# A change to a kernel

A Trainium2 kernel in Tile. Each change is traced through the code before it is run; then its result is given, and at the end why.

## The inputs

From the reference program:

~~~python
D_MODEL = 1024
BATCH = 1
SEQ = 1024
DEPTH = 2
GRID_W = 64
CTX_LEN = 256
N_MOD = 6
EPS = 1e-6
ROPE_THETA = 10000.0
BLOCK = 128
CONV_DIM = 512
MLA_HEADS = 8
MLA_Q_LORA = 256
MLA_KV_LORA = 128
MLA_NOPE = 64
MLA_ROPE = 32
MLA_V = 64
SWA_HEADS = 16
SWA_KV_HEADS = 4
SWA_HEAD_DIM = 64
WINDOW = 128
N_EXPERTS = 16
EC_CAPACITY = 2
D_FF_EXPERT = 1024
AB_SPLITS = [CONV_DIM, 2 * CONV_DIM, 3 * CONV_DIM, 3 * CONV_DIM + MLA_Q_LORA, 3 * CONV_DIM + MLA_Q_LORA + MLA_KV_LORA]
AB_IN = 3 * CONV_DIM + MLA_Q_LORA + MLA_KV_LORA + MLA_ROPE
AB_OUT = CONV_DIM + MLA_HEADS * MLA_V
SWA_QKV = (SWA_HEADS + 2 * SWA_KV_HEADS) * SWA_HEAD_DIM
N_EVEN = (DEPTH + 1) // 2
N_ODD = DEPTH // 2
kernel_name = "hybrid_dit_conv_mla_swa_ecmoe"
_drawn_inputs = setup_inputs
def setup_inputs(seed: int = 0) -> dict:
    key = jax.random.key(seed)
    ks = jax.random.split(key, 32)
    nrm = jax.random.normal
    D, F, E = D_MODEL, D_FF_EXPERT, N_EXPERTS
    f32 = jnp.float32
    return {
        "x": nrm(ks[0], (BATCH, SEQ, D), f32),
        "c": nrm(ks[1], (BATCH, D), f32),
        "ctx": nrm(ks[2], (BATCH, CTX_LEN, D), f32),
        "c_ctx": nrm(ks[3], (D,), f32),
        "mod_w": nrm(ks[4], (DEPTH, D, N_MOD * D), f32) * (0.5 * D ** -0.5),
        "mod_b": nrm(ks[5], (DEPTH, N_MOD * D), f32) * 0.01,
        "norm1_g": 1.0 + 0.01 * nrm(ks[6], (DEPTH, D), f32),
        "norm2_g": 1.0 + 0.01 * nrm(ks[7], (DEPTH, D), f32),
        "ab_w_in": nrm(ks[8], (N_EVEN, D, AB_IN), f32) * D ** -0.5,
        "conv_w": nrm(ks[9], (N_EVEN, 3, CONV_DIM), f32) * 3 ** -0.5,
        "conv_b": nrm(ks[10], (N_EVEN, CONV_DIM), f32) * 0.01,
        "mla_q_norm_g": 1.0 + 0.01 * nrm(ks[11], (N_EVEN, MLA_Q_LORA), f32),
        "mla_w_uq": nrm(ks[12], (N_EVEN, MLA_Q_LORA, MLA_HEADS * (MLA_NOPE + MLA_ROPE)), f32) * MLA_Q_LORA ** -0.5,
        "mla_kv_norm_g": 1.0 + 0.01 * nrm(ks[13], (N_EVEN, MLA_KV_LORA), f32),
        "mla_w_ukv": nrm(ks[14], (N_EVEN, MLA_KV_LORA, MLA_HEADS * (MLA_NOPE + MLA_V)), f32) * MLA_KV_LORA ** -0.5,
        "ab_w_out": nrm(ks[15], (N_EVEN, AB_OUT, D), f32) * AB_OUT ** -0.5,
        "swa_w_qkv": nrm(ks[16], (N_ODD, D, SWA_QKV), f32) * D ** -0.5,
        "swa_sink": nrm(ks[17], (N_ODD, SWA_HEADS), f32) * 0.5,
        "swa_w_out": nrm(ks[18], (N_ODD, SWA_HEADS * SWA_HEAD_DIM, D), f32) * (SWA_HEADS * SWA_HEAD_DIM) ** -0.5,
        "router_w": nrm(ks[19], (DEPTH, D, E), f32) * D ** -0.5,
        "exp_w_gate": nrm(ks[20], (DEPTH, E, D, F), f32) * D ** -0.5,
        "exp_w_up": nrm(ks[21], (DEPTH, E, D, F), f32) * D ** -0.5,
        "exp_w_down": nrm(ks[22], (DEPTH, E, F, D), f32) * F ** -0.5,
        "final_g": 1.0 + 0.01 * nrm(ks[23], (D,), f32),
    }
def setup_inputs(seed=0):
    import zlib
    import numpy as np
    out = dict(_drawn_inputs(seed))
    spreads = {}
    factors = {'ctx': 8.452,
     'mod_b': 4.027,
     'norm1_g': 22.716,
     'norm2_g': 64.0,
     'conv_b': 200.0,
     'mla_q_norm_g': 200.0,
     'mla_w_uq': 10.469,
     'mla_kv_norm_g': 200.0,
     'swa_sink': 8.0,
     'final_g': 200.0,
     'c_ctx': 3.152,
     'mla_w_ukv': 3.641,
     'swa_w_qkv': 2.741,
     'swa_w_out': 2.749}
    for name, (base, spread) in spreads.items():
        noise = np.random.default_rng([zlib.crc32(name.encode()), seed]).standard_normal(out[name].shape)
        drawn = base * np.exp(spread * noise) if base else spread * noise
        out[name] = __import__('jax').numpy.asarray(drawn.astype(out[name].dtype))
    for name, factor in factors.items():
        out[name] = (out[name] * factor).astype(out[name].dtype)
    return out
~~~

## The kernel

This version passes the check below. Parts that the changes do not touch are left out, as marked.

~~~python
import numpy as np
from contextlib import ExitStack, contextmanager
import concourse.bass as bass
from concourse import mybir
from concourse._compat import with_exitstack
from concourse.masks import make_identity
F32 = mybir.dt.float32
QUEUES = {mybir.EngineType.PE, mybir.EngineType.Activation, mybir.EngineType.DVE, mybir.EngineType.Pool, mybir.EngineType.SP}
F32R = mybir.dt.float32r
BF16 = mybir.dt.bfloat16
I32 = mybir.dt.int32
U32 = mybir.dt.uint32
AF = mybir.ActivationFunctionType
ALU = mybir.AluOpType
AX = mybir.AxisListType
# ... lines 16 to 20 left out
NT = NX + NC
TC = NC // 128
TX = NX // 128
TT = NT // 128
E = 16
# ... lines 26 to 34 left out
MLA_ORDER = [
    ("sum0", 1), ("T18", 2), ("S0a", 0), ("ob", 3), ("S0b", 0), ("eM1", 1), ("fin", 3), ("M", 0),
# ... lines 37 to 56 left out
def hybrid_block_kernel(ctx, tc, A, out, dbg=None, upto=99):
# ... lines 58 to 60 left out
    def sbuf(name, side=None):
        return tc.tile_pool(name=name, bufs=1, side=side, reuse_waits="tile")
    const = ctx.enter_context(sbuf("const"))
    dram = ctx.enter_context(tc.tile_pool(name="dram", bufs=1, space=DRAM))
    cur = {}
    @contextmanager
    def psum(name, **tags):
        with tc.tile_pool(name=name, bufs=1, space=PSUM, reuse_waits="tile") as p:
            old = dict(cur)
            cur.clear()
            cur.update(p=p, tags=tags)
            yield
            cur.clear()
            cur.update(old)
    def bank(tag, name):
        bufs, banks = cur["tags"][tag]
# ... lines 77 to 82 stand in the diff
    act.copy(identb, ident)
    rp = ctx.enter_context(sbuf("route"))
    router = {}
    modr = dram.tile([2, 2, 6 * D], F32, name="modr")
    yTd = dram.tile([8, 128, NT], F32, name="yTd")
# ... lines 88 to 97 left out
    def hilo(hi, lo, src):
        act.copy(hi, src)
# ... lines 100 to 134 left out
    def columns(c, rows, scratch, tag):
        n = len(rows) * 8
        for i, r in enumerate(rows):
            sp.dma_start(scratch[i * 8:i * 8 + 8, :], r.rearrange("(k p) -> k p", p=128))
        p = bank(tag, "pcol")
        pe.transpose(p[:, :n], scratch[:n, :], ident[:n, :n])
        act.copy(c, p[:, :n].rearrange("p (r k) -> p r k", k=8))
    class Ring:
        def __init__(self, raws):
            self.raws, self.turn = list(raws), 0
        def more(self, raws):
            self.raws, self.turn = list(raws) + self.raws[self.turn:] + self.raws[:self.turn], 0
        def less(self, pool_):
            self.raws = [r for r in self.raws[self.turn:] + self.raws[:self.turn] if r[0] is not pool_]
            self.turn = 0
        def tile(self, shape, dtype=F32):
            p, bufs = self.raws[self.turn]
            self.turn = (self.turn + 1) % len(self.raws)
            return p.tile(shape, dtype, tag="raw", bufs=bufs, name="raw")
    class Ahead:
        def __init__(self):
            self.st = ExitStack()
            self.pool = self.st.enter_context(sbuf("pre0"))
# ... lines 158 to 162 left out
        def load(self):
            self.raw = [self.read(ring.tile([128, 2, D]), c) for c in range(3)]
            self.first = [ring.tile([128, 2, D], F32R) for _ in range(2)]
# ... lines 166 to 174 left out
    def modulation(cs, l, part, pool_):
        pm = bank("C", "pm")
        for k in range(8):
# ... lines 178 to 182 left out
            w = ring.tile([128, 2048])
# ... lines 184 to 195 left out
    def steps(gen, n):
        for _ in range(n):
            next(gen, None)
    def transposes8(src, n=8):
        outs = []
        for b in range(0, n, 4):
            p = bank("B", "ptr")
# ... lines 203 to 206 left out
    def layer0_conv(hp, wp, cp):
        hT = [[hp.tile([128, 8, 256], F32R, name=f"hT{g}_{i}") for i in range(2)] for g in range(5)]
        csil = hp.tile([128, 16], F32, name="csil")
# ... lines 210 to 213 left out
        cs = hp.tile([128, 8, 2, 16], F32, name="cs")
        dve.tensor_copy(cs, csil.rearrange("p (k s) -> p k s", s=2).unsqueeze(3).to_broadcast([128, 8, 2, 16]))
        cols = hp.tile([128, 2, 2, 8], F32, name="cols0")
        ngc = hp.tile([128, 8], F32, name="ngc")
        class Group:
            def __init__(self, g):
                self.g, self.s, self.p = g, 1 if g == 0 else 0, {}
            def load(self):
                self.x = ring.tile([128, 2, D])
                sp.dma_start(self.x, A["xin"][self.g * 256:(self.g + 1) * 256, :].rearrange("(t p) n -> p t n", p=128))
            def norm(self):
                ss = cp.tile([128, 2], F32, tag="ssx", bufs=2, name="ssx")
                for i in range(2):
                    junk = cp.tile([128, D], F32, tag="junk", bufs=1, name="junk")
                    act.activation(junk, self.x[:, i], AF.Square, accum_out=ss[:, i:i + 1])
                r = rstd(cp, ss, 2, D, "rx")
                self.dg = cp.tile([128, 2, 128], F32, tag="dg", bufs=2, name="dg")
                for i in range(2):
                    dve.tensor_scalar(self.dg[:, i], ident, r[:, i:i + 1], None, op0=ALU.mult)
            def T(self, b, tag="B"):
                p = self.p[b] = bank(tag, "pxn")
                for k in range(2):
                    for i in range(2):
                        f = slice((b * 2 + k) * 128, (b * 2 + k + 1) * 128)
                        pe.matmul(p[:, k * 256 + i * 128:k * 256 + i * 128 + 128], self.x[:, i, f], self.dg[:, i],
                                  start=True, stop=True)
            def parts(self, b):
                for i in range(2):
                    k = b * 2 + i
                    p = self.p[b][:, i * 256:(i + 1) * 256]
                    hi, lo = hT[self.g][0][:, k], hT[self.g][1][:, k]
                    sc, sh = cols[:, self.s, 1, k:k + 1], cols[:, self.s, 0, k:k + 1]
                    act.activation(hi, p, AF.Identity, scale=sc, bias=sh)
                    h = cp.tile([128, 256], F32, tag="h", bufs=2, name="h")
                    dve.tensor_scalar(h, p, sc, sh, op0=ALU.mult, op1=ALU.add)
                    (pool if i else dve).tensor_sub(lo, h, hi.bitcast(F32))
        class Chunk:
            def __init__(self, c0, n):
                self.c0, self.n, self.raw, self.wh, self.wl = c0, n, [], [], []
            def load(self, i):
                raw = ring.tile([128, 4, self.n])
# ... lines 255 to 263 left out
        groups = [Group(g) for g in range(5)]
        first = modulation(cs, 0, 0, wp)
        groups[0].load()
        steps(first, 1)
        groups[0].norm()
        steps(first, 2)
        chunks[0].load(0)
        groups[0].T(0, "A")
        groups[0].T(1, "A")
        steps(first, 2)
        chunks[0].parts()
        chunks[0].parts()
        groups[0].T(2, "A")
        groups[0].T(3, "A")
        steps(first, 3)
        chunks[0].load(1)
        groups[1].load()
        pc = bank("B", "pcol")
        pe.transpose(pc[:, :8], ngr, ident[:8, :8])
        act.copy(ngc, pc[:, :8])
# ... lines 284 to 287 left out
        pc = bank("B", "pcol")
# ... lines 289 to 298 left out
        groups[0].parts(0)
        groups[0].parts(1)
        chunks[0].parts()
        chunks[0].parts()
        groups[0].parts(2)
        groups[0].parts(3)
        groups[1].norm()
        cw = cp.tile([128, 4, 4], F32, name="cw")
        sp.dma_start(cw, A["convp"])
        for g in range(2, 5):
            groups[g].load()
        rest = modulations(cs, [(0, 1), (0, 2), (1, 0), (1, 1), (1, 2)], wp)
        turn = [0]
        for j in range(4):
# ... lines 313 to 315 left out
            y = cp.tile([128, NT], F32, tag="y", bufs=1, name="y")
            for c in (0, NC + 1, NC + 2, NT + 3):
                dve.memset(z[:, c:c + 1], 0.0)
            def proj(f, g):
                p = bank("A", "pc")[:, :256]
# ... lines 321 to 329 stand in the diff
                yy = y[:, yo:yo + n]
                dve.tensor_scalar(yy, z[:, zo - 1:zo - 1 + n], cw[:, j, 0:1], None, op0=ALU.mult)
                dve.scalar_tensor_tensor(yy, z[:, zo:zo + n], cw[:, j, 1:2], yy, op0=ALU.mult, op1=ALU.add)
                dve.scalar_tensor_tensor(yy, z[:, zo + 1:zo + 1 + n], cw[:, j, 2:3], yy, op0=ALU.mult, op1=ALU.add)
            def gate(g, p):
                sl = slice(g * 256, (g + 1) * 256)
                dve.scalar_tensor_tensor(y[:, sl], y[:, sl], cw[:, j, 3:4], p, op0=ALU.add, op1=ALU.mult)
            for g in range(5):
                sl = slice(g * 256, (g + 1) * 256)
                nxt = groups[g + 1] if j == 0 and g < 4 else None
                z0 = 1 if g == 0 else 3 + g * 256
                def ahead(bs):
                    if nxt:
                        for b in bs:
# ... lines 344 to 360 stand in the diff
                    chunks[j + 1].load(1)
                    chunks[j + 1].parts()
                    chunks[j + 1].parts()
            taps(NC + 3, NC, NX)
            for g in range(1, 4):
# ... lines 366 to 374 left out
        return hT, chunks[4], rest
    def latents(lp, hT, w, rest, kvT, kT, latT):
        glat = lp.tile([128, 384], F32, name="glat")
        load_bcast(glat[:, :256], A["mla_q_norm_g"], 0, 256)
        load_bcast(glat[:, 256:], A["mla_kv_norm_g"], 0, 128)
        rc, rsn = [lp.tile([128, TX, 32], F32, name=n) for n in ("rc", "rsn")]
        for i, t in enumerate((rc, rsn)):
            sp.dma_start(t, A["rope32"][i].rearrange("(t p) c -> p t c", p=128))
        class Latent:
            def __init__(self, g):
                self.g = g
                self.ss = lp.tile([128, 4], F32, tag="ssl", bufs=2, name="ssl")
                self.p, self.q, self.lat = {}, {}, {}
            def M(self, i):
                p = self.p[i] = bank("A", "pl")[:, :416]
                for k in range(8):
                    mm3(p, hT[self.g][0][:, k, i * 128:i * 128 + 128], hT[self.g][1][:, k, i * 128:i * 128 + 128],
                        w.wh[k], w.wl[k], k == 0, k == 7)
            def sq(self, i):
                junk = lp.tile([128, 256], F32, tag="junk", bufs=1, name="junkl")
                act.activation(junk, self.p[i][:, :256], AF.Square, accum_out=self.ss[:, 2 * i:2 * i + 1])
                act.activation(junk[:, :128], self.p[i][:, 256:384], AF.Square, accum_out=self.ss[:, 2 * i + 1:2 * i + 2],
                               scale=float(np.sqrt(2.0)))
            def norm(self):
                r = rstd(lp, self.ss, 4, 256, "rl")
                for i in range(2):
                    t, p = self.g * 2 + i, self.p[i]
                    lat = self.lat[i] = lp.tile([128, 416], F32, tag="lat", bufs=4, name="lat")
                    kr = lat[:, 384:416]
                    if t < TC:
                        act.copy(kr, p[:, 384:416])
                    else:
                        t2 = lp.tile([128, 2, 32], F32, tag="krt", bufs=2, name="krt")
                        kv_ = p[:, 384:416].rearrange("p (a b q) -> p a b q", a=2, b=2)
                        sv = rsn[:, t - TC, :].rearrange("p (a b q) -> p a b q", a=2, b=2)
                        tv = t2[:, 1, :].rearrange("p (a b q) -> p a b q", a=2, b=2)
                        dve.tensor_tensor(t2[:, 0, :], p[:, 384:416], rc[:, t - TC, :], op=ALU.mult)
                        dve.tensor_tensor(tv[:, :, 0, :], kv_[:, :, 1, :], sv[:, :, 0, :], op=ALU.mult)
                        dve.tensor_tensor(tv[:, :, 1, :], kv_[:, :, 0, :], sv[:, :, 1, :], op=ALU.mult)
                        dve.tensor_add(kr, t2[:, 0, :], t2[:, 1, :])
                    dve.scalar_tensor_tensor(lat[:, :256], p[:, :256], r[:, 2 * i:2 * i + 1], glat[:, :256], op0=ALU.mult, op1=ALU.mult)
                    dve.scalar_tensor_tensor(lat[:, 256:384], p[:, 256:384], r[:, 2 * i + 1:2 * i + 2], glat[:, 256:],
                                             op0=ALU.mult, op1=ALU.mult)
            def T(self, i):
                q, lat = bank("B", "plt"), self.lat[i]
                for b in range(3):
                    pe.transpose(q[:, b * 128:(b + 1) * 128], lat[:, b * 128:(b + 1) * 128], ident)
                pe.transpose(q[:96, 384:512], lat[:, 320:416], ident)
                t = self.g * 2 + i
                ts = slice(t * 128, (t + 1) * 128)
                hilo(latT[0][:, :, ts], latT[1][:, :, ts], q[:, :256].rearrange("p (k t) -> p k t", t=128))
# ... lines 426 to 454 stand in the diff
                ring.less(rx)
            r_ = rs.enter_context(sbuf("l0r", side="right"))
            kvT = [r_.tile([128, NT], F32R, name=f"kvT{i}") for i in range(2)]
# ... lines 458 to 465 stand in the diff
        with sbuf("l0a") as ap_, sbuf("l0t") as tp:
            V = [ap_.tile([128, 8, 2, 64], F32R, name=f"V{t}") for t in range(TT)]
            wk = [ap_.tile([128, 512], F32R, name=f"wk{i}") for i in range(2)]
            kT.append([ap_.tile([96, NT], F32R, name=f"kT1_{i}") for i in range(2)])
            qT = {}
            class Head:
                def K(self, h, j, tag="O"):
                    kh, kl = kT[h % 2]
# ... lines 474 to 477 left out
                    if j in (0, 2, 4):
# ... lines 479 to 481 left out
                        mm3(o, wk[0][:, h * 64:(h + 1) * 64], wk[1][:, h * 64:(h + 1) * 64],
                            kvT[0][:, c0:c0 + n], kvT[1][:, c0:c0 + n], True, True)
                        self.ops.append((kh[:64, c0:c0 + n], kl[:64, c0:c0 + n], o))
                    if j in (1, 3, 4):
                        t0 = {1: 0, 3: 4, 4: 8}[j]
                        n = min(4, TT - t0)
# ... lines 488 to 491 left out
                        self.ops.append((qT[h][0][:, ts], qT[h][1][:, ts], p[:96, o0:o0 + n * 128]))
                def Khi(self):
                    for hi, lo, src in self.ops:
                        act.copy(hi, src)
                def Klo(self):
# ... lines 497 to 514 stand in the diff
                    qtok += [q2[:, 0], q2[:, 1]]
                sc = float(np.float32(96.0) ** np.float32(-0.5))
                def values(t):
                    ts = slice(t * 128, (t + 1) * 128)
                    p = bank("A", "pv")
                    mm3(p, kvT[0][:, ts], kvT[1][:, ts], wv[0], wv[1], True, True)
                    pv = p.rearrange("p (h d) -> p h d", d=64)
                    hilo(V[t][:, :, 0, :], V[t][:, :, 1, :], pv)
                def queries(t):
                    ts = slice(t * 128, (t + 1) * 128)
                    qt = qtok[t]
                    for c in range(2):
                        p = bank("A", "pq")[:, :384]
                        for k in range(2):
                            mm3(p, latT[0][:, k, ts], latT[1][:, k, ts],
                                wq[0][:, k, c * 384:(c + 1) * 384], wq[1][:, k, c * 384:(c + 1) * 384], k == 0, k == 1)
                        act.activation(qt[:, c * 4:(c + 1) * 4, :], p.rearrange("p (h d) -> p h d", d=96), AF.Copy, scale=sc)
                    if t >= TC:
                        t1 = qp.tile([128, 8, 32], F32, tag="t1", bufs=2, name="t1")
                        t2 = qp.tile([128, 8, 32], F32, tag="t2", bufs=2, name="t2")
# ... lines 535 to 538 left out
                        dve.tensor_tensor(t1, rot, rc[:, t - TC, :].unsqueeze(1).to_broadcast([128, 8, 32]), op=ALU.mult)
                        for b in range(2):
                            dve.tensor_tensor(t5[:, :, :, b, :], r5[:, :, :, 1 - b, :],
                                              s4[:, :, b, :].unsqueeze(1).to_broadcast([128, 8, 2, 8]), op=ALU.mult)
                        dve.tensor_add(rot, t1, t2)
                def head0(j):
# ... lines 545 to 558 stand in the diff
                head0(4)
            if "q0" in dbg:
                for t in range(TT):
                    pool.dma_start(dbg["q0"][t * 128:(t + 1) * 128], qtok[t])
            rq.close()
# ... lines 564 to 566 left out
            with sbuf("l0b") as bp, psum("l0s", S=(2, 2), M=(1, 1), T=(2, 1), O=(1, 1)):
                class Pair:
# ... lines 569 to 575 left out
                    def scores(self, o, u, c0, n):
                        t = self.g * 2 + u
                        qh, ql = qT[self.h]
                        kh, kl = kT[self.h % 2]
                        mm3(o, qh[:, t * 128:(t + 1) * 128], ql[:, t * 128:(t + 1) * 128],
                            kh[:, c0:c0 + n], kl[:, c0:c0 + n], True, True)
                    def M(self):
                        self.Mb = bank("M", "pm")
                        for u in range(2):
                            self.scores(self.Mb[:, u * 256:u * 256 + 256], u, self.nk - 256, 256)
                    def mxM(self):
                        dve.tensor_reduce(self.mxm, self.Mb.rearrange("p (u k) -> p u k", u=2), axis=AX.X, op=ALU.max, negate=True)
# ... lines 588 to 593 left out
                    def mx(self, u):
                        if self.g:
                            nm = self.sm[u][:, 2:3]
                            dve.tensor_reduce(nm, self.Sb[u], axis=AX.X, op=ALU.max, negate=True)
# ... lines 598 to 615 left out
                    def T(self, u, c):
                        if self.PT is None:
                            self.PT = [bp.tile([128, 10, 256], F32R, tag=f"pt{i}", bufs=2, name=f"pt{i}") for i in range(2)]
                        b0 = int(c)
                        n = min(4, self.nb - b0)
                        if n <= 0:
                            return
                        p = bank("T", "ppt")
                        for j in range(n):
                            pe.transpose(p[:, j * 128:(j + 1) * 128], self.P[u][:, (b0 + j) * 128:(b0 + j + 1) * 128], ident)
                        us = slice(u * 128, (u + 1) * 128)
                        self.last[u, c] = (self.PT[0][:, b0:b0 + n, us], self.PT[1][:, b0:b0 + n, us],
                                           p[:, :n * 128].rearrange("p (b q) -> p b q", q=128))
                    def hi(self, u, c):
                        if (u, c) in self.last:
                            hi, lo, pv = self.last[u, c]
                            act.copy(hi, pv)
# ... lines 633 to 636 left out
                    def N(self):
                        self.po = bank("O", "po")
                        for u in range(2):
                            pe.transpose(self.po[:64, 256 + u * 128:256 + (u + 1) * 128],
                                         self.sm[u][:, 0:1].to_broadcast([128, 64]), ident)
# ... lines 642 to 647 left out
                    def ob(self):
                        self.obt = bp.tile([64, 256], F32, tag="ob", bufs=2, name="ob")
                        act.copy(self.obt, self.po[64:128, :256])
                    def fin(self):
                        oo = bp.tile([64, 256], F32, tag="oo", bufs=2, name="oo")
                        dve.tensor_add(oo, self.po[:64, :256], self.obt)
                        dve.tensor_tensor(oo, oo, self.po[:64, 256:512], op=ALU.mult)
                        h, g = self.h, self.g
                        sp.dma_start(yTd[4 + h // 2, (h % 2) * 64:(h % 2) * 64 + 64, g * 256:(g + 1) * 256], oo)
# ... lines 657 to 663 stand in the diff
                        hn, hj = step // 5 + 1, step % 5
                        if step == 35:
                            pre.load()
                        if step == 40:
                            pre.load_y()
# ... lines 669 to 680 left out
        return pre
    class Weights:
        def __init__(self, l, ring, split):
            self.ring, self.split = ring, split
            self.more, self.less, self.tile = ring.more, ring.less, ring.tile
            self.raw, self.ready = [], []
            self.todo = []
            for e in range(E):
# ... lines 689 to 700 left out
        def parts(self, raw, eng=None):
            wh, wl = [self.split.tile(list(raw.shape), F32R, tag=t, bufs=4, name=t) for t in ("wh", "wl")]
            act.copy(wh, raw)
# ... lines 704 to 714 left out
    class OutWeights:
        def __init__(self, name, w_dram, bufs):
            self.st = ExitStack()
            self.pool = self.st.enter_context(sbuf(name))
# ... lines 719 to 755 left out
    class OutTile:
# ... lines 757 to 767 left out
        def hi(self):
            act.copy(self.yh, self.yT)
        def lo(self):
            dve.tensor_sub(self.yl, self.yT, self.yh.bitcast(F32))
        def M(self, n, ks):
            o, ns = self.o, slice(n * 512, (n + 1) * 512)
            if 0 in ks:
                self.pp[n] = bank("A", "pw")
            for k in ks:
                for a, b in ((self.yh, o.wl), (self.yh, o.wh), (self.yl, o.wh)):
                    pe.matmul(self.pp[n], a[:, k], b[k // 2][:, k % 2, ns], start=(k == 0 and b is o.wl),
                              stop=(k == 7 and a is self.yl))
                    yield
# ... lines 781 to 789 left out
        def sq(self, n):
            act.activation(self.pp[n], self.x[:, n * 512:(n + 1) * 512], AF.Square, accum_out=self.ss[:, n:n + 1])
        def norm(self):
            ss = self.wp.tile([128, 1], F32, tag="nss", bufs=2, name="nss")
            dve.tensor_add(ss, self.ss[:, 0:1], self.ss[:, 1:2])
            rstd(self.wp, ss, 1, D, "n", self.o.rr[self.s][:, self.i:self.i + 1])
# ... lines 796 to 803 left out
        def T(self, b):
            self.pt[b] = bank("B", "pxT")
            for j in range(4):
                pe.transpose(self.pt[b][:, j * 128:(j + 1) * 128], self.x[:, (b * 4 + j) * 128:(b * 4 + j + 1) * 128], ident)
        def copy(self, b):
            if b == 0:
                self.xT = self.wp.tile([128, 8, 128], F32, tag="xT", bufs=1, name="xT")
            act.copy(self.xT[:, b * 4:b * 4 + 4, :], self.pt[b].rearrange("p (k t) -> p k t", t=128))
        def R(self):
            lg = self.o.lg
            if self.s not in lg:
                lg[self.s] = bank("C", "lg")
            c0 = self.i * E
            for k in range(8):
                pe.matmul(lg[self.s][:, c0:c0 + E], self.xT[:, k], router[self.o.l, self.s][0][:, k], start=k == 0, stop=k == 7)
    def mixer_out(l, w_out, res_x, res_c, h2x_, acc_x_, routed, W):
        with sbuf("ow") as wp, psum("owp", A=(4, 1), B=(2, 1), C=(2, 1)), tc.manual_schedule(engines=QUEUES):
            o = Out(l, w_out, res_x, res_c, h2x_, acc_x_, W, wp)
            tiles = [OutTile(o, t) for t in list(range(TC, TT)) + ([0, 1] if l == 0 else [])]
# ... lines 823 to 840 left out
            def steps(j):
# ... lines 842 to 844 left out
                if y:
                    y.xn(1)
                    y.keep()
                    y.sq(1)
# ... lines 849 to 852 left out
                m0, m1 = x.M(0, range(8)), x.M(1, range(8))
                if j == 0:
                    for k in range(0, 8, 2):
                        yield from x.M(0, range(k, k + 2))
                        yield from x.M(1, range(k, k + 2))
                    x.xn(0)
                    x.sq(0)
                    z.hi()
                    z.lo()
                    x.T(0)
                    x.copy(0)
# ... lines 864 to 867 left out
                y.T(1)
                if not y.s:
                    y.norm()
                y.copy(1)
# ... lines 872 to 884 left out
                x.sq(0)
# ... lines 886 to 888 left out
                x.T(0)
                x.copy(0)
# ... lines 891 to 900 left out
            def last(y):
                y.xn(1)
                y.keep()
                y.sq(1)
                y.T(1)
                if not y.s:
                    y.norm()
                y.copy(1)
# ... lines 909 to 914 left out
            for j in range(8):
                run(steps(j))
                if j == 1:
                    W.load(W.first)
            if l == 0:
                rest = steps(8)
                take(rest, 15)
                def more():
                    yield from rest
                    yield from steps(9)
                    yield from last(tiles[9])
            else:
                rest = last(tiles[7])
                next(rest)
                def more():
                    yield from rest
# ... lines 931 to 939 left out
            if l == 0:
                W.convert(1, pool)
                for y in tiles[8:]:
                    y.norm()
# ... lines 944 to 959 left out
    def load_routers(tag, l, ss, scratch):
        rw = scratch[:, 0].rearrange("p (k e) -> p k e", e=E)
        sp.dma_start(rw, A["router_w"][l].rearrange("(k p) e -> p k e", p=128))
        for i, s in enumerate(ss):
            c = scratch[:, 1 + 2 * i, :24].rearrange("p (r k) -> p r k", k=8)
            columns(c, [mod_row(l, s, 4), A["norm2_g"][l], mod_row(l, s, 3)], scratch[:, 2 + 2 * i], tag)
# ... lines 966 to 976 stand in the diff
        lv = lg[:, :nt * E].rearrange("p (t e) -> p t e", e=E)
        m = wp.tile([128, nt], F32, tag=f"rm{s}", name="rm")
        aff = (rp if s else wp).tile(W, F32, tag=f"raff{s}", name="raff")
        dve.tensor_tensor(aff, lv, rr[:, :nt].unsqueeze(2).to_broadcast(W), op=ALU.mult)
        yield
        dve.tensor_tensor(aff, aff, router[l, s][1].unsqueeze(1).to_broadcast(W), op=ALU.add)
        yield
        dve.reduce_max(m, aff, axis=AX.X)
        yield
        dve.tensor_tensor(aff, aff, m.unsqueeze(2).to_broadcast(W), op=ALU.subtract)
        act.activation(aff, aff, AF.Exp)
        yield
        dve.reduce_sum(m, aff, axis=AX.X)
# ... lines 990 to 992 left out
        dve.tensor_tensor(aff, aff, m.unsqueeze(2).to_broadcast(W), op=ALU.mult)
        yield
        return aff
    def route_ctx(wp, aff):
        cap = 2 * NC // E
        work = [wp.tile([E, NC], F32, tag="cwork", bufs=2, name="work") for i in range(2)]
        p = bank("B", "paf")
        for j in range(TC):
            pe.transpose(p[:E, j * 128:(j + 1) * 128], aff[:, j, :], ident)
        act.copy(work[0], p[:E, :NC])
        val = wp.tile([E, cap], F32, name="cval")
        ids = wp.tile([E, cap], U32, name="cids")
# ... lines 1005 to 1011 left out
        idf = wp.tile([E, cap], F32, name="cidf")
        dve.tensor_copy(idf, ids)
        p = bank("B", "pidx")
        gi = rp.tile([128, E], I32, tag="cgi", name="cgi")
        gv = rp.tile([128, E], F32, tag="cgv", name="cgv")
        gg = rp.tile([128, 4], I32, tag="cgg", name="cgg")
        for j in range(4):
            js = slice(32 * j, 32 * j + 32)
            pe.matmul(p[js, :E], idf, ident[:E, :E], start=True, stop=True)
            pe.matmul(p[js, E:2 * E], val, ident[:E, :E], start=True, stop=True)
        for j in range(4):
            js = slice(32 * j, 32 * j + 32)
            dve.tensor_scalar(gi[js, :], p[js, :E], 4.0, float(j), op0=ALU.mult, op1=ALU.add)
            dve.tensor_copy(gg[js, :], p[js, j:E:4])
        dve.tensor_copy(gv, p[:, E:2 * E])
        return gi, gv, gg
    def route_x(wp, lg, rr, l, tk, routed):
        aff = yield from softmax_experts(wp, lg, rr, TX, l, 0)
        p = bank("B", "paf")
        pe.transpose(p[:, :128], aff.rearrange("p t e -> p (t e)"), ident)
        work = [wp.tile([128, 128], F32, tag="rwork", bufs=2, name="work") for _ in range(2)]
        act.copy(work[0], p[:, :128])
# ... lines 1034 to 1046 left out
        act.copy(pair[:, :, 0], val)
# ... lines 1048 to 1053 left out
        while n > 16:
            n //= 2
            b = wp.tile([max(n, 32), 128], F32, tag="rb", bufs=2, name="rb")
# ... lines 1057 to 1077 left out
        tau = wp.tile([E, 1], F32, name="tau")
        dve.tensor_reduce(tau, c, axis=AX.X, op=ALU.min)
        yield
        p = bank("B", "ptau")
        pe.transpose(p[:, :E], tau.to_broadcast([E, 128]), ident[:E, :E])
        tm = wp.tile([128, E], F32, name="tm")
        sc = wp.tile([128, 6], F32, name="rsc")
        tc_, g, q, x1, cn = [sc[:, i:i + 1] for i in range(5)]
        dve.tensor_tensor(tm, p[:, :E], tk[:, 384:400], op=ALU.mult)
        yield
        dve.reduce_sum(tc_, tm, axis=AX.X)
        yield
        cm = wp.tile([128, 128], F32, tag="rb", bufs=2, name="rcm")
# ... lines 1091 to 1094 left out
        p = bank("B", "pcn")
# ... lines 1096 to 1103 left out
        p = bank("B", "poff")
        pe.matmul(p[:, :256], cn.to_broadcast([128, 128]), tk[:, 128:384], start=True, stop=True)
        ind = wp.tile([128, 112], F32, tag="rb", bufs=2, name="rind")
# ... lines 1107 to 1110 left out
        dve.reduce_sum(tm, ind.rearrange("p (t e) -> p e t", e=E), axis=AX.X)
        yield
        flat = rp.tile([128, E], I32, tag="flat", name="flat")
        dve.tensor_tensor(flat, tk[:, 400:416], tm, op=ALU.subtract)
        yield
        def look_up(e):
            gp = rp.tile([128, 2], F32, tag="gp", bufs=4, name="gp")
            pool.indirect_dma_start(out=gp, out_offset=None, in_=lists[l],
                                    in_offset=bass.IndirectOffsetOnAxis(ap=flat[:, e:e + 1], axis=0))
# ... lines 1120 to 1149 left out
    def moe(l, h2x_, acc_x_, routed, W, gates2, extra, last, early=None, then=None):
        gi, gv = {}, {}
        with sbuf("moe") as mp, psum("mop", A=(4, 1), B=(2, 1), C=(2, 1)):
# ... lines 1153 to 1279 left out
    def layer1_mixer(st1, last, load_qkv, w_qkv, cols, x_first):
        with sbuf("l1w") as wp, psum("l1p", A=(4, 1), B=(2, 1), C=(2, 1)):
# ... lines 1282 to 1291 left out
            class Tile:
# ... lines 1293 to 1321 left out
                def sq(self):
                    self.xr = wp.tile([128, D], F32, tag="xr", bufs=2, name="xr")
                    self.ss = wp.tile([128, 1], F32, tag="ss", bufs=3, name="ss")
                    act.activation(self.xr, self.xt, AF.Square, accum_out=self.ss)
                def norm(self):
                    r = rstd(wp, self.ss, 1, D, "r")
                    act.activation(self.xr, self.xt, AF.Copy, scale=r[:, 0:1])
                def T(self):
                    self.pt = transposes8(self.xr)
                    self.hh = wp.tile([128, 8, 128], F32R, tag="hh", bufs=2, name="hh")
                    self.hl = wp.tile([128, 8, 128], F32R, tag="hl", bufs=2, name="hl")
# ... lines 1333 to 1342 left out
                def M(self, steps, *cols_):
                    if 0 in steps:
                        for c in cols_:
                            self.pp[c] = bank("A", "pqkv")
                    for k in steps:
                        for c in cols_:
                            cc = slice(c * 512, (c + 1) * 512)
                            mm3(self.pp[c], self.hh[:, k], self.hl[:, k], wh[k][:, cc], wl[k][:, cc], k == 0, k == 7)
# ... lines 1351 to 1381 left out
            with tc.manual_schedule(engines=QUEUES):
# ... lines 1383 to 1411 left out
                for j in range(TT):
                    x = tiles[j]
                    x1_, x2 = tiles[j + 1:j + 2], tiles[j + 2:j + 3]
                    def turn():
# ... lines 1416 to 1433 left out
                    for y in x2:
                        y.add()
                        y.sq()
                        y.norm()
                    x.kv()
                    if not x.s:
                        if j:
                            x.M(range(8), 0)
                        if j in (1, 8):
                            turn()
                        x.q(0)
                        if j:
                            x.M(range(8), 1)
# ... lines 1447 to 1449 left out
        pre = OutWeights("pre1", A["swa_w_out"], 4)
        with sbuf("l1a") as ap_, sbuf("l1k", side="right") as kp, psum("l1s", S=(2, 2), B=(2, 1), O=(1, 1), R=(1, 1)):
            kT = [ap_.tile([128, 4, NT], F32R, name=f"k1T{i}") for i in range(2)]
            V = []
            for t in range(TT):
# ... lines 1455 to 1464 left out
                for i in range(2):
                    p = bank("B", "pkt")
# ... lines 1467 to 1469 left out
                    (act.copy if i else dve.tensor_copy)(kT[i][:, :, ts], p.rearrange("p (h t) -> p h t", t=128))
# ... lines 1471 to 1473 left out
            act.copy(mkb, mk)
# ... lines 1475 to 1479 left out
            def q_block(i):
# ... lines 1481 to 1483 left out
                (pool.tensor_copy if i else act.copy)(qq[:, :, 0, :], qt)
                (pool if i else dve).tensor_sub(qq[:, :, 1, :], qt, qq[:, :, 0, :].bitcast(F32))
                yTs[i] = ap_.tile([128, 8, 128], F32, tag="yT", bufs=2, name="yT1")
            class Unit:
# ... lines 1488 to 1497 left out
                def Q(self):
                    self.qp = bank("B", "pqT")
                    for j in range(4):
                        pe.transpose(self.qp[:, j * 128:(j + 1) * 128].bitcast(F32R),
                                     qqs[self.i][:, self.kv * 4 + j].rearrange("p i d -> p (i d)"), identr)
                def Qh(self):
                    self.qT = ap_.tile([128, 4, 128], F32R, tag="qT", bufs=2, name="qT1")
                    act.copy(self.qT, self.qp.rearrange("p (h t) -> p h t", t=128))
                def S(self, h):
# ... lines 1507 to 1510 left out
                    for n in range(2):
                        pe.matmul(pc, q, kT[1 - n][:, kv, :NC], start=n == 0, stop=n == 1)
                    for n in range(2):
                        pe.matmul(pl, q, kT[1 - n][:, kv, l0:l0 + nl], start=n == 0, stop=False)
# ... lines 1515 to 1517 left out
                def mx(self, h):
                    hd = self.kv * 4 + h
                    nm = self.nm[:, h:h + 1]
                    dve.tensor_reduce(nm, self.Sb[h][:, NC:NC + self.nk], axis=AX.X, op=ALU.max, negate=True)
# ... lines 1522 to 1526 left out
                def T(self, h):
                    p = bank("B", "ppt1")
                    for j in range(4):
                        pe.transpose(p[:, j * 128:(j + 1) * 128], self.P[h][:, j * 128:(j + 1) * 128], ident)
                    if self.PT is None:
                        self.PT = [ap_.tile([128, 5, 4, 128], F32R, tag=f"pt{n}", bufs=2, name="pt1") for n in range(2)]
                    self.last["i", h] = [t[:, 0:4, h, :] for t in self.PT] + [p.rearrange("p (b q) -> p b q", q=128)]
                def V(self, h):
                    if self.nb == 5:
                        p = bank("B", "ppv1")
# ... lines 1537 to 1539 left out
                def hi(self, h, k="i"):
                    if (k, h) in self.last:
                        hi, lo, src = self.last[k, h]
                        act.copy(hi, src)
# ... lines 1544 to 1558 left out
                def N(self):
                    self.pr = bank("R", "pr1")
                    for h in range(4):
                        pe.transpose(self.pr[:64, h * 128:(h + 1) * 128], self.sm[:, h:h + 1].to_broadcast([128, 64]), ident)
# ... lines 1563 to 1571 left out
                def ob(self):
                    self.o1 = ap_.tile([64, 512], F32, tag="ob", bufs=2, name="ob1")
                    act.copy(self.o1, self.po[64:128, :])
                def ot(self):
                    self.o2 = ap_.tile([64, 512], F32, tag="ot", bufs=2, name="ot1")
                    act.copy(self.o2, self.po[:64, :])
# ... lines 1578 to 1590 left out
            with tc.manual_schedule():
                q_block(0)
                for step in range(len(units) + depth):
                    if step == 2:
                        pre.load(4)
# ... lines 1596 to 1602 left out
                            run_token(p, name)
        if "att1" in dbg:
            for j in range(8):
                pool.dma_start(dbg["att1"][j], yTd[j, :, NC:])
        return pre
# ... lines 1608 to 1614 stand in the diff
        split = st.enter_context(sbuf("split0", side="right"))
        W = Weights(0, ring, split)
        W.first = 3
        gates2 = load_gates2(0, split)
        routed = {}
        mixer_out(0, pre, lambda t: A["xin"][NC + t * 128:NC + (t + 1) * 128, :],
                  lambda t: A["xin"][t * 128:(t + 1) * 128, :], h2x, acc_x, routed, W)
        pre.close()
        if upto < 5:
            return
        last = Last(st1.enter_context(sbuf("last0")))
        w_qkv = []
        cols = last.pool.tile([128, 5, 8], F32, name="cols")
        def early():
            scratch = W.tile([128, 16, 128])
            columns(cols, [mod_row(1, 0, 0), mod_row(1, 1, 0), mod_row(1, 0, 1), mod_row(1, 1, 1), A["norm1_g"][1]],
                    scratch[:, 15], "B")
            for s in range(2):
                dve.scalar_tensor_tensor(cols[:, 2 + s], cols[:, 2 + s], 1.0, cols[:, 4], op0=ALU.add, op1=ALU.mult)
            load_routers("B", 1, (0,), scratch)
        def load_qkv():
            raw = ring.tile([128, 1536])
# ... lines 1637 to 1640 left out
        def ahead():
            raw = ring.tile([128, 2, D])
            tc.keep_in_program_order(sp.dma_start(raw, acc_x[0:256, :].rearrange("(t p) n -> p t n", p=128)))
            x_first.update({TC + i: raw[:, i] for i in range(2)})
            for _ in range(4):
                load_qkv()
        moe(0, h2x, acc_x, routed, W, gates2, 2, last, early, ahead)
    if upto < 5.5:
        return
    pre = layer1_mixer(st1, last, load_qkv, w_qkv, cols, x_first)
    if upto < 7:
        return
    with ExitStack() as st:
        ring = st.enter_context(sbuf("ring1", side="right"))
        W = Weights(1, Ring([(ring, 3)] * 3 + [(pre.pool, 4)] * 4), ring)
        W.first = 7
        gates2 = load_gates2(1, ring)
        routed = {}
        mixer_out(1, pre, lambda t: x1[t * 128:(t + 1) * 128, :], None, h2x1, acc_x1, routed, W)
        with sbuf("fin") as fp:
            last = Last(fp)
            moe(1, h2x1, acc_x1, routed, W, gates2, 2, last)
            with psum("finp", F=(8, 1)):
# ... lines 1664 to 1688 left out
    pre.close()
def _tables(dim):
# ... lines 1691 to 1697 left out
    c = np.concatenate([np.cos(ar), np.cos(ar), np.cos(ac), np.cos(ac)], axis=1)
    s = np.concatenate([-np.sin(ar), np.sin(ar), -np.sin(ac), np.sin(ac)], axis=1)
    return np.stack([c, s]).astype(f32)
def _layout(i):
    f = {}
    f["xin"] = np.concatenate([i["ctx"][0], i["x"][0]], axis=0)
    f["cvec"] = np.stack([i["c"][0].reshape(8, 128).T, i["c_ctx"].reshape(8, 128).T], axis=2).reshape(128, 16)
# ... lines 1705 to 1709 left out
    f["convp"] = np.concatenate([i["conv_w"][0], i["conv_b"]], axis=0).reshape(4, 4, 128).transpose(2, 1, 0)
# ... lines 1711 to 1715 left out
    f["w_qkv"] = np.concatenate([i["swa_w_qkv"][0][:, :1024], i["swa_w_qkv"][0][:, 1024:]], axis=1)
# ... lines 1717 to 1727 left out
    t, e, e16 = te // E, te % E, np.arange(E)
    same = e[:, None] == e[None, :]
    f["route"] = np.concatenate([same, same & (t[:, None] < t[None, :]), same & (t[:, None] == t[None, :] - 1),
                                 e[:, None] == e16[None, :], e16[None, :] * 128 + te[:, None],
                                 te[:, None], t[:, None] * 128], axis=1).astype(np.float32)
    return {k: np.ascontiguousarray(v) for k, v in f.items()}
def kernel(**inputs):
# ... lines 1735 to 1738 left out
    arrays, A = {}, {}
    for name, a in _layout({k: np.asarray(v) for k, v in inputs.items()}).items():
        arrays[f"in_{name}_dram"] = a
        A[name] = nc.dram_tensor(f"in_{name}_dram", a.shape, mybir.dt.from_np(a.dtype), kind="ExternalInput").ap()
# ... lines 1743 to 1747 left out
~~~

## The check

Each version is built for the chip and then run in the instruction-level simulator with its race detector on. The run must end, and the outputs must be finite and agree with the reference within bounds. A version can fail by a data race, a semaphore race, a deadlock, NaN or inf, wrong values, a read of memory that it has not written, or a refusal by the build. The simulator fills memory that was never written with NaN and refuses most reads of bytes that still belong to an earlier tile. Tile gives a tile its slot at its first write; tiles of one tag take their slots in the order in which the code first writes them, while other ready work may be reordered; a deadlock over slots is found when the kernel is built.

## Change 1, to the kernel above

~~~diff
--- before.py
+++ after.py
@@ -77,6 +77,8 @@
         return cur["p"].tile([128, 512 * banks], F32, tag=tag, bufs=bufs, name=name)
     ident = const.tile([128, 128], F32, name="ident")
     make_identity(nc, ident)
+    ones = const.tile([128, 1], F32, name="ones")
+    dve.memset(ones, 1.0)
     identr = const.tile([128, 128], F32R, name="identr")
     act.copy(identr, ident)
     identb = const.tile([128, 128], BF16, name="identb")
@@ -321,9 +323,9 @@
                 for k in range(8):
                     mm3(p, w.wh[k][:, f * 128:(f + 1) * 128], w.wl[k][:, f * 128:(f + 1) * 128],
                         hT[g][0][:, k, :], hT[g][1][:, k, :], k == 0, k == 7)
-                if j:
+                if j or g > 1:
                     turn[0] += 1
-                    if turn[0] % 3:
+                    if turn[0] % 4:
                         next(rest, None)
                 return p
             def taps(zo, yo, n):
@@ -344,17 +346,23 @@
                             nxt.T(b)
                         for b in bs:
                             nxt.parts(b)
+                if g:
+                    ahead((0, 1))
                 act.copy(gcs[:, sl], proj(1, g))
+                if g:
+                    ahead((2, 3))
                 p = proj(2, g)
-                ahead((0, 1))
+                if not g:
+                    ahead((0, 1))
                 dve.tensor_tensor(z[:, z0:z0 + 256], p, gcs[:, sl], op=ALU.mult)
-                if g == 0:
+                if not g:
                     p = proj(0, 0)
+                    ahead((2, 3))
+                if j == 0 and g < 3:
+                    groups[g + 2].norm()
+                if not g:
                     taps(1, 0, NC)
                     gate(0, p)
-                ahead((2, 3))
-                if j == 0 and g < 3:
-                    groups[g + 2].norm()
                 if g == 1:
                     chunks[j + 1].load(0)
                 if g == 3:
@@ -426,29 +434,27 @@
                 hilo(kvT[0][:, ts], kvT[1][:, ts], q[:, 256:384])
                 hilo(kT[0][64:96, ts], kT[1][64:96, ts], q[64:96, 384:512])
         lats = [Latent(g) for g in range(5)]
-        for g in range(6):
-            x, y = lats[g] if g < 5 else None, lats[g - 1] if g else None
+        for g in range(5):
+            x, y = lats[g], lats[g - 1] if g else None
+            if g == 2:
+                load_routers("B", 0, (0, 1), scratch)
             for i in range(2):
-                if x:
-                    x.M(i)
-                    x.sq(i)
+                x.M(i)
+                x.sq(i)
                 if y:
                     y.T(i)
-            if x:
+            if g < 4:
                 x.norm()
-                steps(rest, 2)
-            if g == 1:
-                load_routers("B", 0, (0, 1), ring.tile([128, 16, 128]))
-            if g == 3:
+            if g == 0:
                 steps(rest, 99)
+                scratch = ring.tile([128, 16, 128])
                 raws = ring.tile([128, 2, 768]), ring.tile([128, 1024])
                 sp.dma_start(raws[0], A["mla_w_uq"].rearrange("(k p) c -> p k c", p=128))
                 sp.dma_start(raws[1], A["w_ukv"])
-        return raws
+        return raws, lats[4]
     def layer0_mixer():
         rs = ExitStack()
-        with psum("l0p", A=(4, 1), B=(2, 1), C=(2, 1)), tc.manual_schedule(engines=QUEUES), \
-                sbuf("l0h") as hp, sbuf("l0w") as wp:
+        with psum("l0p", A=(4, 1), B=(2, 1), C=(2, 1)), sbuf("l0h") as hp, sbuf("l0w") as wp:
             with sbuf("l0c") as cp, sbuf("rawx", side="right") as rx:
                 ring.more([(rx, 3)] * 3)
                 hT, chunk, rest = layer0_conv(hp, wp, cp)
@@ -458,8 +464,8 @@
             kT = [[r_.tile([96, NT], F32R, name=f"kT0_{i}") for i in range(2)]]
             rq = ExitStack()
             latT = [rq.enter_context(sbuf(f"l0n{i}", side="right")).tile([128, 2, NT], F32R, name=f"latT{i}") for i in range(2)]
-            with sbuf("l0l") as lp:
-                raws = latents(lp, hT, chunk, rest, kvT, kT[0], latT)
+            lp = rq.enter_context(sbuf("l0l", side="right"))
+            raws, tail = latents(lp, hT, chunk, rest, kvT, kT[0], latT)
         raw1 = st1.enter_context(sbuf("raw1"))
         ring.more([(raw1, 2)] * 2)
         pre = Ahead()
@@ -497,18 +503,17 @@
                     for hi, lo, src in self.ops:
                         dve.tensor_sub(lo, src, hi.bitcast(F32))
             hd = Head()
-            with sbuf("l0q") as qp, psum("l0v", A=(5, 1), B=(2, 1)), tc.manual_schedule(engines=QUEUES):
+            with sbuf("l0q") as qp, psum("l0v", A=(4, 1), B=(2, 1), C=(2, 1)):
                 rawq, rawk = raws
                 wv = [qp.tile([128, 512], F32R, name=f"wv{i}") for i in range(2)]
                 wq = [qp.tile([128, 2, 768], F32R, name=f"wq{i}") for i in range(2)]
                 hilo(wv[0], wv[1], rawk[:, 512:])
+                tail.norm()
                 hilo(wk[0], wk[1], rawk[:, :512])
                 hilo(wq[0], wq[1], rawq)
                 rc, rsn = [qp.tile([128, TX, 32], F32, name=n) for n in ("rc2", "rsn2")]
                 for i, t in enumerate((rc, rsn)):
                     sp.dma_start(t, A["rope32"][i].rearrange("(t p) c -> p t c", p=128))
-                for i in range(2):
-                    pool.tensor_copy(kT[1][i][64:96, :], kT[0][i][64:96, :].bitcast(F32))
                 qtok = []
                 for i in range(5):
                     q2 = ring.tile([128, 2, 8, 96])
@@ -545,14 +550,18 @@
                     hd.K(0, j, "B")
                     hd.Khi()
                     hd.Klo()
-                for t in range(3):
+                for t in range(5):
                     values(t)
+                for i in range(2):
+                    tail.T(i)
+                for i in range(2):
+                    pool.tensor_copy(kT[1][i][64:96, :], kT[0][i][64:96, :].bitcast(F32))
                 head0(0)
                 head0(2)
                 for t in range(TT):
                     queries(t)
-                    if t + 3 < TT:
-                        values(t + 3)
+                    if t + 5 < TT:
+                        values(t + 5)
                     if t == 5:
                         head0(1)
                 head0(3)
@@ -657,7 +666,7 @@
                 pairs = [(h, g) for h in range(8) for g in range(5)]
                 depth = max(k for _, k in MLA_ORDER)
                 obj = {}
-                with tc.manual_schedule():
+                if True:
                     for step in range(len(pairs) + depth):
                         if step < len(pairs):
                             obj[step] = Pair(*pairs[step])
@@ -966,11 +975,12 @@
             dve.scalar_tensor_tensor(c[:, 0], c[:, 0], 1.0, c[:, 1], op0=ALU.add, op1=ALU.mult)
             ra = rp.tile([128, 8, E], F32, tag="rA", bufs=2, name="rA")
             dve.tensor_tensor(ra, rw, c[:, 0].unsqueeze(2).to_broadcast([128, 8, E]), op=ALU.mult)
+            sh = scratch[:, 2 + 2 * i].rearrange("p (k e) -> p k e", e=E)
+            dve.tensor_tensor(sh, rw, c[:, 2].unsqueeze(2).to_broadcast([128, 8, E]), op=ALU.mult)
             pb = bank(tag, "prb")
-            for k in range(8):
-                pe.matmul(pb[:, :E], c[:, 2, k:k + 1].to_broadcast([128, 128]), rw[:, k], start=k == 0, stop=k == 7)
+            pe.matmul(pb[:, :128], ones.to_broadcast([128, 128]), scratch[:, 2 + 2 * i], start=True, stop=True)
             rb = rp.tile([128, E], F32, tag="rB", bufs=2, name="rB")
-            act.copy(rb, pb[:, :E])
+            dve.reduce_sum(rb, pb[:, :128].rearrange("p (k e) -> p e k", e=E), axis=AX.X)
             router[l, s] = ra, rb
     def softmax_experts(wp, lg, rr, nt, l, s):
         W = [128, nt, E]
@@ -1608,7 +1618,8 @@
     st1 = ExitStack()
     raw0 = st1.enter_context(sbuf("raw0"))
     ring = Ring([(raw0, 3)] * 3)
-    pre = layer0_mixer()
+    with tc.manual_schedule(engines=QUEUES):
+        pre = layer0_mixer()
     if upto < 4:
         return
     with ExitStack() as st:
~~~

### Trace

1. The hunks in order.
 - `ones`, [128,1] F32 in `const`, set by a DVE memset.
 - `proj`: `rest` advances from j=0, g=2, at 3 calls in 4.
 - Conv loop: `ahead`, `norm`, `taps` and `gate` are reordered (PSUM tags A and B, hT, dg).
 - `latents`: five trips. Group 4's `norm` and `T` are deferred as `tail`. `load_routers` moves to g=2; `rest` is drained and the ring tiles are taken at g=0.
 - `layer0_mixer`: the inner manual schedules go, and pool `l0l` moves to the right side inside `rq`.
 - `l0v`: A 5→4, a C tag is named; `tail.norm` and `tail.T` go in, the `kT[1]` copy moves, and the value lead goes 3→5.
 - The attention schedule becomes `if True`.
 - Router bias: DVE product, one matmul, DVE reduce.
 - One outer `manual_schedule(engines=QUEUES)` encloses `layer0_mixer`.

2. `ones`: who writes it before the matmul reads it? `dve.memset(ones, 1.0)` covers all 128 partitions, outside and ahead of every use. The matmul takes `ones.to_broadcast([128, 128])`, both operands F32, K=128. The output `pb[:, :128]` is 512 B of a 2 KiB bank. It is legal.

3. Router arithmetic. `sh` views `scratch[:, 2 + 2 * i]` as 8×16 and receives `rw[p,k,e] * c[p,2,k]` on all 128 partitions. That row was the row buffer that `columns` transposed; the transpose reads it earlier, and Tile tracks that write-after-read on the same tile. For i=0 the rows are 0, 1, 2, for i=1 they are 0, 3, 4, so nothing still needed is overwritten. The matmul gives column (k,e) the sum over p, and `"p (k e) -> p e k"` with `axis=AX.X` sums over k. The result equals the removed eight-matmul sum up to rounding. DVE has one PSUM input, which the Trainium skill's PSUM page permits.

4. Conv order, j=0. At g=0: proj(1,0), proj(2,0), `ahead((0,1))` on group 1, proj(0,0), `ahead((2,3))`, `groups[2].norm()`, taps, gate. Group 1 was normed before the loop. At g=1: T and parts of group 2 for 0,1, then proj(1,1), then 2,3, then proj(2,1), then `groups[3].norm()`. Group 2's dg exists, from g=0. At g=3: group 4, normed at g=2. dg has two buffers and each norm follows the previous group's four T calls. Each `ahead` pair takes two B banks and reads both before the next pair. hT[g+1] is complete before its first proj. `gate(0, p)` holds one A bank of four, with no A allocation between.

5. Can earlier `rest` calls deadlock on the ring? While rx is open there are six slots. The tiles ahead are chunk 0's second raw, then x of groups 1, 2, 3, 4, then chunk 1's first raw at g=1. A weight at g=2 follows in the slot of chunk 0's second raw, whose parts were done before the loop. The next one replaces x of group 1, transposed at g=0. Turn 3, at g=3, replaces x of group 2, used at g=1. The tiles after it replace x of groups 3 and 4, used at g=2 and at the start of g=3. Every displaced reader is earlier in program order. In later j trips at most four proj calls lie between a load at g=1 and the end of g=3, fewer than six tiles. The inside of `modulation` is partly left out; nothing printed contradicts the count.

6. `latents`. Trip g=0: M, sq twice, norm, then `steps(rest, 99)`, then three ring tiles. rx was removed by `ring.less(rx)`, so these share raw0's three slots with finished modulation weights. `raws` are written first, `scratch` at g=2; three tiles fit three slots. At g=2 the mod rows 3 and 4 have been issued, because `rest` was drained. Trip g=1 transposes group 0, already normed. Trip g=4 runs M and sq of group 4 and T of group 3, and leaves two A tiles in `l0p` unread by norm.

7. Are those two PSUM tiles lost when `l0p` closes? `psum` passes `reuse_waits="tile"`, and a tile's release depends on all its accessors, later reads included. The overlap matters only if something in `l0v` writes PSUM ahead of `tail.norm()` in program order. The lines before it are `hilo(wv[0], wv[1], rawk[:, 512:])`, SBUF to SBUF. The first PSUM writes are the later `values(0)` matmuls. So whichever banks `l0v`'s A and B receive, a waiting write stands behind the read, never before it; no circular wait and no bank clash. C is only named in the tags, never asked for in the printed `l0v` lines. Whether the builder objects to access after a pool's end is not printed; no printed line refuses it.

8. SBUF for `tail`: `glat`, `rc`, `rsn`, `ssl` and `lat` live in `lp`, now held by `rq` until `rq.close()`, after the last `tail.T`. The right side is pushed l0r, l0n0, l0n1, l0l and popped in reverse. `hT` and the chunk weights, freed with `l0h` and `l0w`, are touched only by M. `lat` has four buffers: two for group 3, two for the tail.

9. Who reads group 4's columns before `tail.T`? `values(0..4)` read kvT columns 0 to 639; tail writes 1024 to 1279. `head0`, `queries` and the `kT[1]` copy all follow `tail.T`. `values(t + 5)` then covers 5 to 9. A with four banks suffices, as each tile is read right after its matmuls. `tail.T` takes two B banks, each evacuated by its own hilo calls.

10. Space in the `l0q` phase. The addition is l0l: glat 1536, tables 2048, lat 6656, junk 1024, krt 512, and small statistics: about 12 KiB. With latT 20 KiB and l0q about 22.5 KiB the phase-only part is near 55 KiB. The attention phase, after `rq.close()`, holds PT alone at 40 KiB plus P, ob and oo, so it is likely the larger peak. The full total cannot be formed.

11. The outer schedule. SP keeps program order through attention. `pre.load()` at step 35 writes ring tiles over qtok, whose transposes for head 7 are asked for at steps 30 to 34, earlier on PE. yTd stores precede it or follow it without SP needing a later instruction. The five q2 tiles take two raw1 slots and three raw0 slots whose readers (`rawq`, `rawk`, scratch) were issued earlier. No reverse wait shows.

12. Weighing: the riskiest access is the tail's read of `l0p` banks after the pool ends; it is closed by `tail.norm()` standing before the first `values` matmul, with per-tile reuse waits. Residual doubt lies in the SBUF total and builder treatment of that late read. The forecast is a pass.

Verdict before the run: it passes the check (chance of passing: 75 in 100).

### Result

The version passed the check.

## Why change 1 passed

A near version read memory that it had not written, or went out of bounds:

~~~text
RuntimeError: Attempt to read data for sbuf tensor kT0_0_2588 (id: 224) accessed memory that's potentially conflicting with
  - raw_2536 (line 155, id: 217)
~~~

From that version to this one:

~~~diff
--- before.py
+++ after.py
@@ -515,6 +515,4 @@
                 for i, t in enumerate((rc, rsn)):
                     sp.dma_start(t, A["rope32"][i].rearrange("(t p) c -> p t c", p=128))
-                for i in range(2):
-                    pool.tensor_copy(kT[1][i][64:96, :], kT[0][i][64:96, :].bitcast(F32))
                 qtok = []
                 for i in range(5):
@@ -557,4 +555,6 @@
                 for i in range(2):
                     tail.T(i)
+                for i in range(2):
+                    pool.tensor_copy(kT[1][i][64:96, :], kT[0][i][64:96, :].bitcast(F32))
                 head0(0)
                 head0(2)
~~~

The deferral of group 4 could most easily have broken the copy `pool.tensor_copy(kT[1][i][64:96, :], kT[0][i][64:96, :].bitcast(F32))`. It reads all 1280 columns of rows 64 to 95. In the printed code those rows of `kT[0]` are written only by `hilo(kT[0][64:96, ts], kT[1][64:96, ts], q[64:96, 384:512])` in `Latent.T`. There the parameter `kT` is the outer `kT[0]`. Group 4 covers t = 8 and 9, columns 1024 to 1279, and now gets that write only at `tail.T(i)`. In this version the copy stands after both calls, so Tile orders it behind the writes.

The near version had the copy above `qtok = []`, before `tail.T`. Tile orders a read only behind writes earlier in program order, so those 256 columns had no writer yet. The message names the read tensor, `kT0_0`, and the earlier owner of its bytes, `raw_2536`. That tile likely came from `rawx`, a right-side pool closed before `l0r` opened.

The rule is the check's: most reads of bytes still belonging to an earlier tile are refused, the near version's copy among them. In the kernel before the change, `latents` transposed group 4 before it returned. On a chip the near version would likely give odd heads wrong position rows for the last 256 keys; not run.

The trace in hindsight. The forecast was right. Step 9 decided it: tail writes columns "1024 to 1279" and "the `kT[1]` copy all follow `tail.T`". That is the line the near version lacks, though the step gives it one clause, and step 12 instead ranks the late PSUM read as riskiest.

Step 10 is false in one number: "l0q about 22.5 KiB". The printed tiles take 4096 + 12288 + 2048 + 4096 = 22528 bytes, which is 22 KiB; with about 12 KiB of `l0l` and 20 KiB of `latT` the phase holds about 54 KiB, not "near 55 KiB".

Steps 5, 6 and 11 rest partly on left-out lines (`modulation`, chunk parts, `pre.load`). The pass settles the SBUF total and the builder's acceptance of reads after `l0p` closes.

To carry over. When the last trip of a producer loop is deferred, list each later read that spans its whole output, bulk copies on other engines included, and check that each stands after the deferred write in program order.
